# A change to a kernel

A Trainium2 kernel in Tile. Each change is traced through the code before it is run; then its result is given, and at the end why.

## The inputs

From the reference program:

~~~python
D_MODEL = 1024
BATCH = 1
SEQ = 512
DEPTH = 1
NSA_WIDTH = D_MODEL // 2
POOL_WIDTH = D_MODEL // 4
SGU_WIDTH = D_MODEL // 4
MIX_WIDTH = NSA_WIDTH + POOL_WIDTH + SGU_WIDTH
NSA_HEADS = 8
NSA_KV_GROUPS = 2
HEADS_PER_GROUP = NSA_HEADS // NSA_KV_GROUPS
HEAD_DIM = NSA_WIDTH // NSA_HEADS
KV_WIDTH = NSA_KV_GROUPS * HEAD_DIM
GATE_WIDTH = NSA_HEADS * 3
CMP_STRIDE = 16
CMP_LEN = 2 * CMP_STRIDE
CMP_HIDDEN = 2 * HEAD_DIM
SEL_BLOCK = 64
SEL_TOPK = 16
N_LOCAL_SEL = 2
SEL_RATIO = SEL_BLOCK // CMP_STRIDE
SEL_AGG = (1.0, 2.0, 2.0, 2.0, 1.0)
FORCE_SCORE = 1e9
WINDOW = 512
Q_BLOCK = 128
REL_BUCKETS = 32
REL_MAX_DIST = 1024
POOL_WINDOWS = (2, 4, 8, 16)
POOL_GROUPS = len(POOL_WINDOWS)
POOL_CH = POOL_WIDTH // POOL_GROUPS
SGU_GROUPS = 4
SGU_CH = SGU_WIDTH // SGU_GROUPS
SGU_CHUNK = 128
IN_WIDTHS = (NSA_WIDTH, KV_WIDTH, KV_WIDTH, KV_WIDTH, KV_WIDTH, KV_WIDTH, KV_WIDTH,
             GATE_WIDTH, POOL_WIDTH, SGU_WIDTH, SGU_WIDTH)
MEM_LEN = 256
def setup_inputs(seed: int = 0) -> dict:
    key = jax.random.key(seed)
    ks = iter(jax.random.split(key, 40))
    def nrm(shape, scale):
        return jax.random.normal(next(ks), shape, F32) * scale
    def gain(shape):
        return 1.0 + 0.1 * jax.random.normal(next(ks), shape, F32)
    L, D, H2 = DEPTH, D_MODEL, 2 * FFN_HIDDEN
    return {
        'x': nrm((BATCH, SEQ, D), 1.0),
        'mem': nrm((BATCH, MEM_LEN, D), 1.0),
        'rel_bias': nrm((REL_BUCKETS, NSA_HEADS), 0.2),
        'mix_norm_pre': gain((L, D)),
        'mix_norm_post': gain((L, D)),
        'w_in': nrm((L, D, IN_WIDTH), D ** -0.5),
        'cmp_pos': nrm((L, 2, CMP_LEN, HEAD_DIM), 0.1),
        'cmp_w1': nrm((L, 2, CMP_LEN, HEAD_DIM, CMP_HIDDEN), (CMP_LEN * HEAD_DIM) ** -0.5),
        'cmp_b1': nrm((L, 2, CMP_HIDDEN), 0.01),
        'cmp_w2': nrm((L, 2, CMP_HIDDEN, HEAD_DIM), CMP_HIDDEN ** -0.5),
        'cmp_b2': nrm((L, 2, HEAD_DIM), 0.01),
        'pool_w': nrm((L, POOL_GROUPS, POOL_CH, POOL_CH), POOL_CH ** -0.5),
        'pool_scale': gain((L, POOL_WIDTH)),
        'sgu_norm_g': gain((L, SGU_WIDTH)),
        'sgu_norm_b': nrm((L, SGU_WIDTH), 0.01),
        'sgu_w': nrm((L, SGU_GROUPS, SGU_CHUNK, SGU_CHUNK), SGU_CHUNK ** -0.5),
        'sgu_b': gain((L, SGU_GROUPS, SGU_CHUNK)),
        'w_out': nrm((L, MIX_WIDTH, D), MIX_WIDTH ** -0.5),
        'mem_norm_pre': gain((L, D)),
        'mem_norm_kv': gain((L, D)),
        'mem_norm_post': gain((L, D)),
        'w_mq': nrm((L, D, D), D ** -0.5),
        'w_mk': nrm((L, D, D), D ** -0.5),
        'w_mv': nrm((L, D, D), D ** -0.5),
        'w_mo': nrm((L, D, D), D ** -0.5),
        'ffn_norm_pre': gain((L, D)),
        'ffn_norm_post': gain((L, D)),
        'w_up': nrm((L, D, H2), D ** -0.5),
        'conv_w': nrm((L, CONV_WIDTH, H2), CONV_WIDTH ** -0.5),
        'conv_b': nrm((L, H2), 0.01),
        'w_down': nrm((L, FFN_HIDDEN, D), FFN_HIDDEN ** -0.5),
    }
def setup_inputs(seed=0):
    import zlib
    import numpy as np
    out = dict(_drawn_inputs(seed))
    spreads = {}
    factors = {'cmp_b1': 23.272, 'cmp_b2': 8.0, 'sgu_norm_b': 8.0, 'conv_b': 8.0}
    for name, (base, spread) in spreads.items():
        noise = np.random.default_rng([zlib.crc32(name.encode()), seed]).standard_normal(out[name].shape)
        drawn = base * np.exp(spread * noise) if base else spread * noise
        out[name] = __import__('jax').numpy.asarray(drawn.astype(out[name].dtype))
    for name, factor in factors.items():
        out[name] = (out[name] * factor).astype(out[name].dtype)
    return out
~~~

## The kernel

This version passes the check below. Parts that the changes do not touch are left out, as marked.

~~~python
import math
from contextlib import ExitStack
import numpy as np
import concourse.bass as bass
import concourse.tile as tile
from concourse import mybir
from concourse._compat import with_exitstack
F32 = mybir.dt.float32
F32R = mybir.dt.float32r
BF16 = mybir.dt.bfloat16
AF = mybir.ActivationFunctionType
OP = mybir.AluOpType
AX = mybir.AxisListType
PSUM = bass.MemoryType.PSUM
S, D, P = 512, 1024, 128
KT = D // P
TT = S // P
NH, HD = 8, 64
NCMP = S // 16 - 1
ML = 256
H2, FH = 5632, 2816
FT = FH // P
NBUCK = 32
XR = 640
EPS = 1e-6
BIG = 1e30
# ... lines 27 to 41 left out
def trunk_kernel(ctx, tc, x, mem, rel_bias, mix_norm_pre, mix_norm_post, w_in, cmp_pos, cmp_w1,
# ... lines 43 to 47 left out
    w_in, w_out, w_up, w_down = w_in[0], w_out[0], w_up[0], w_down[0]
    w_mq, w_mk, w_mv, w_mo = w_mq[0], w_mk[0], w_mv[0], w_mo[0]
    def pool_of(stack, name, bufs=1, **k):
        return stack.enter_context(tc.tile_pool(name=name, bufs=bufs, reuse_waits="tile", **k))
    def f(ap):
        return ap.bitcast(F32)
    def split(hi, lo, src, eng=None):
        lo_eng, hi_eng = eng if isinstance(eng, tuple) else (eng or nc.vector, None)
        return (nc.scalar.copy(hi, src) if hi_eng is None else hi_eng.tensor_copy(hi, src),
                lo_eng.tensor_tensor(lo, src, f(hi), OP.subtract))
# ... lines 58 to 62 left out
    def slot8(name, dt=F32):
        return mf.tile([P, 4, S], dt, name=name, tag="m8")
    def slot2(k, name, dt=F32):
        return mf.tile([P, S], dt, name=name, tag=f"m2{k}")
    def slot16(k, shape, name, dt=F32R):
        return rp.tile(shape, dt, name=name, tag=f"a{k}")
    ident = cst.tile([P, P], F32, name="ident")
    neghalf = cst.tile([P, 4], F32, name="neghalf")
    nc.vector.memset(neghalf, -0.5)
    tabA = cst.tile([P, P], F32, name="tabA")
    tabB = cst.tile([P, 89], F32, name="tabB")
    def small(name):
        return cst.tile([P, 4], F32, name=name, tag=name, bufs=4)
    def gain(dst, src):
        nc.sync.dma_start(dst, bass.AP(tensor=src.tensor, offset=src.offset, ap=[[0, P], [1, D]]))
        return dst
    def power(t, n):
        r = small("nr")[:, :n]
        nc.gpsimd.tensor_tensor(r, t, neghalf[:, :n], OP.pow)
        return r
    def norm_T(src, g, dst, i, junk, hn, pstile, parts=2):
        t = None
        for half in range(parts):
            ss = small("ss")[:, 0:1]
            n = D // parts
            c = slice(half * n, half * n + n)
            nc.scalar.activation(junk, src[:, c], AF.Square, accum_out=ss)
            t2 = small("nt")[:, 0:1]
            if half == 0:
                nc.vector.tensor_scalar(t2, ss, 1.0 / D, EPS, OP.mult, OP.add)
            else:
                nc.vector.scalar_tensor_tensor(t2, ss, 1.0 / D, t, OP.mult, OP.add)
            t = t2
        r = power(t, 1)
        for half in range(2):
            h = hn(half)
            c = slice(half * 512, half * 512 + 512)
            gc = g[half] if isinstance(g, list) else g[:, c]
            nc.vector.scalar_tensor_tensor(h, src[:, c], r, gc, OP.mult, OP.mult)
            pt = pstile()
            for k in range(4):
                tr = nc.tensor.transpose(pt[:, k, :], h[:, k * P:(k + 1) * P], ident)
            o = (slice(None), i // 2, slice(half * 4, half * 4 + 4), slice(i % 2 * P, i % 2 * P + P))
            done = split(dst[0][o], dst[1][o], pt)
        return (tr,) + done
    def post_first(o, g, y, junk):
        ss = small("ss")[:, 0:1]
        nc.scalar.activation(junk, o, AF.Square, accum_out=ss)
        t = small("nt2")[:, 0:1]
        nc.vector.tensor_scalar(t, ss, 1.0 / D, EPS, OP.mult, OP.add)
        nc.vector.tensor_tensor(y, o, g[:, 0:512], OP.mult)
        return t
    def post_second(o, g, y0, y1, t0, xs, junk, done=None):
        ss = small("s2")[:, 0:1]
        nc.scalar.activation(junk, o, AF.Square, accum_out=ss)
        nc.vector.tensor_tensor(y1, o, g[:, 512:1024], OP.mult)
        t = small("n2")[:, 0:1]
        nc.vector.scalar_tensor_tensor(t, ss, 1.0 / D, t0, OP.mult, OP.add)
        r = power(t, 1)
        for k, y in ((0, y0), (1, y1)):
            c = slice(k * 512, k * 512 + 512)
            nc.vector.scalar_tensor_tensor(xs[:, c], y, r, xs[:, c], OP.mult, OP.add)
            if done is not None:
                done(c)
    def raw_load(raw, parts, nk, half):
        ncol = sum(src.shape[1] for src in parts)
        rv = raw[:, :nk // 2 * ncol].rearrange("p (k c) -> p k c", k=nk // 2)
        c0 = 0
        for src in parts:
            w = src.shape[1]
            sr = src.rearrange("(k p) c -> p k c", p=P)
            nc.sync.dma_start(rv[:, :, c0:c0 + w], sr[:, half * nk // 2:(half + 1) * nk // 2, :])
            c0 += w
    def wload(parts, nk, ncol, pool=None, engs=(None, None), raws=None):
        pool = pool or wpool
        hi = pool.tile([P, 2048], F32R, name="wh")
        lo = pool.tile([P, 2048], F32R, name="wl")
        n = nk // 2 * ncol
        for half in range(2):
            raw = raws[half] if raws else wpool.tile([P, 1024], F32, name="wr", bufs=3)
            if not raws:
                raw_load(raw, parts, nk, half)
            split(hi[:, half * n:half * n + n], lo[:, half * n:half * n + n], raw[:, :n], engs[half])
        return (hi[:, :2 * n].rearrange("p (k c) -> p k c", k=nk),
                lo[:, :2 * n].rearrange("p (k c) -> p k c", k=nk))
    def mm3(o, lh, ll, rh, rl, first, last):
        nc.tensor.matmul(o, lh, rh, start=first, stop=False)
        nc.tensor.matmul(o, lh, rl, start=False, stop=False)
        nc.tensor.matmul(o, ll, rh, start=False, stop=last)
    def after(*insts):
        st = ExitStack()
        for i_ in insts:
            if i_ is not None:
                st.enter_context(tc.issue_after(i_.ins))
        return st
    FREE = (None,) * KT
    def chan(o, w, c0, act, h=None, pace=FREE):
        wh, wl = w
        ah, al = act
        hs = slice(None) if h is None else h
        for k in range(KT):
            with after(pace[k]):
                mm3(o, wh[:, k, c0:c0 + P], wl[:, k, c0:c0 + P], ah[:, hs, k, :], al[:, hs, k, :],
                    k == 0, k == KT - 1)
    def hv(o):
        return o.rearrange("p (h c) -> p h c", h=2)
    def chan_halves(jobs, act):
        for h in range(2):
            for o, w, c0 in jobs:
                chan(hv(o)[:, h], w, c0, act, h)
    def tokmm(o, act, i, w, kk, first, last, pace=FREE):
        h, c = i // 2, slice(i % 2 * P, i % 2 * P + P)
        for k in range(4):
            kt = kk * 4 + k
            with after(pace[k]):
                mm3(o, act[0][:, h, kt, c], act[1][:, h, kt, c], w[0][:, k, :], w[1][:, k, :],
                    first and k == 0, last and k == 3)
    def tokrow(o, act, i, ws, order, pace=FREE):
        for n, kk in enumerate(order):
            tokmm(o, act, i, ws[kk], kk, n == 0, n == 1, pace[n * 4:])
    def act_pair(pool, tag):
        return (pool.tile([P, 2, KT, 256], F32R, name=tag + "h", tag=tag + "h"),
                pool.tile([P, 2, KT, 256], F32R, name=tag + "l", tag=tag + "l"))
    mixn = slot8("mixn")
    mixs = [slot2(k, f"mixs{k}") for k in range(4)]
    hT = (slot16(0, [P, 2, KT, 256], "hTh"), slot16(1, [P, 2, KT, 256], "hTl"))
    with ExitStack() as at:
        att = pool_of(at, "att")
        ps = pool_of(at, "ps1", space=PSUM)
        def mm_tile():
            return ps.tile([P, S], F32, name="mm", tag="mm", bufs=2)
        def qk_tile(shape=(P, S)):
            return ps.tile(list(shape), F32, name="qk", tag="qk", bufs=3)
        def tp_tile():
            return ps.tile([P, 4, P], F32, name="tp", tag="tp", bufs=2)
        QA = [att.tile([P, 4, S], F32R, name=f"q{g}", tag=f"q{g}") for g in range(2)]
        Q = [QA[h // 4][:, h % 4, :] for h in range(NH)]
        KHL = [att.tile([P, 2, 2, S], F32R, name=f"khl{g}", tag=f"khl{g}") for g in range(2)]
        KH, KL = [k[:, 0] for k in KHL], [k[:, 1] for k in KHL]
        V = att.tile([P, TT, 2, 2, P], F32R, name="vall")
        KC = att.tile([P, 608], F32R, name="kc")
        CB = att.tile([P, NH, 32], F32, name="cb")
        scr2 = tc.dram_tile([NH, 16, XR // 16], F32, name="fscr2")
        VC = [att.tile([P, 4, P], F32R, name=f"vc{g}") for g in range(2)]
        G = att.tile([P, TT, 24], F32, name="gates")
        gx = att.tile([P, TT, 24], F32, name="gx")
        pc = att.tile([P, 2, 17], F32, name="pc")
        scr = tc.dram_tile([NH, XR], F32, name="fscr")
        with ExitStack() as p0:
            xp = pool_of(p0, "xp")
            xt = [xp.tile([P, D], F32, name=f"xt{i}") for i in range(TT)]
            grow = xp.tile([1, D], F32, name="grow")
            ones = xp.tile([1, P], F32, name="ones")
            nc.vector.memset(ones, 1.0)
            nc.scalar.dma_start(grow, mix_norm_pre)
            raws = [[xp.tile([P, D], F32, name=f"raw{a}{b}") for b in range(2)] for a in range(2)]
# ... lines 219 to 228 left out
            idi = xp.tile([P, P], mybir.dt.int32, name="idi")
            nc.gpsimd.iota(idi, pattern=[[1, P]], base=0, channel_multiplier=-1)
            nc.vector.tensor_scalar(ident, idi, 0.0, None, op0=OP.is_equal)
            junk = xp.tile([P, D], BF16, name="junk")
            gpre = [qk_tile(), ps.tile([P, S], F32, name="av", tag="av", bufs=1)]
            for half in range(2):
                nc.tensor.matmul(gpre[half], ones, grow[:, half * 512:half * 512 + 512], start=True, stop=True)
            def norm0(i):
                norm_T(xt[i], gpre, hT, i, junk,
                       lambda k: xp.tile([P, 512], F32, name="hn", tag="hn", bufs=2), tp_tile, 1)
# ... lines 239 to 245 left out
            smA = xp.tile([P, P], F32, name="smA")
            smB = xp.tile([89, P], F32, name="smB")
# ... lines 248 to 257 left out
            oh = xp.tile([64, XR], F32, name="oh")
            q.dma_start(oh, onehot)
            q.dma_start(pc, pconst)
            rb = xp.tile([64, 32], F32, name="rb")
# ... lines 262 to 264 left out
            rbn = xp.tile([64, 32], F32, name="rbn")
# ... lines 266 to 271 left out
            fs = xp.tile([32, XR], F32, name="fs")
# ... lines 273 to 277 left out
            fs2 = xp.tile([32, 16, XR // 16], F32, name="fs2")
# ... lines 279 to 284 left out
            nc.vector.memset(f(KC), 0.0)
        def q_load(g, pool=None):
            return wload([w_in[:, g * 256:(g + 1) * 256]], KT, 256, pool,
                         engs=(None, None if g else nc.gpsimd))
        def q_proj(g, w, pace=FREE * 2):
            for t in range(2):
                o = mm_tile()
                chan(hv(o), w, t * P, hT, None, pace[t * KT:])
                for s in range(2):
                    qh = Q[g * 4 + t * 2 + s]
                    src = o[s * 64:(s + 1) * 64, :]
                    nc.scalar.activation(qh[0:64, :], src, AF.Copy, scale=-0.125)
                    nc.vector.scalar_tensor_tensor(qh[64:128, :], src, -0.125, f(qh[0:64, :]),
                                                   OP.mult, OP.subtract)
        with ExitStack() as p1:
# ... lines 300 to 304 left out
            for kind in range(2):
                o = jobs[kind][0]
                b = cp.tile([P, 16, 2, NCMP], F32, name=f"bk{kind}")
# ... lines 308 to 327 left out
            for kind in range(2):
                w1 = []
                w1s = cmp_w1[0, kind].rearrange("(m two) d e -> (two d) m e", two=2)
                for m in range(2):
                    t_ = cp.tile([P, 1024], F32, name=f"w1_{kind}{m}")
# ... lines 333 to 341 left out
                if kind == 0:
                    h = cp.tile([P, 2, 32], F32, name="hk")
# ... lines 344 to 346 left out
                else:
                    for g in range(2):
                        h = cp.tile([P, 4, 32], F32, name=f"hv{g}")
# ... lines 350 to 354 left out
            w2k = cp.tile([P, P], F32, name="w2k")
            for j in range(2):
                nc.sync.dma_start(w2k[:, j * 64:(j + 1) * 64], cmp_w2[0, 0])
            w2v = cp.tile([P, 64], F32, name="w2v")
            nc.sync.dma_start(w2v, cmp_w2[0, 1])
            b2v = cp.tile([P, 64], F32, name="b2v")
            b2a = cmp_b2[0, 1:2, :]
            nc.sync.dma_start(b2v, bass.AP(tensor=b2a.tensor, offset=b2a.offset, ap=[[0, P], [1, 64]]))
            bm = cp.tile([P, 4], F32, name="bm")
            nc.vector.memset(bm, 0.0)
            for h in range(4):
                nc.vector.memset(bm[32 * h:32 * h + 32, h:h + 1], 1.0)
            po = mm_tile()[:, :64]
            nc.tensor.matmul(po, w2k, hid[0].rearrange("p g c -> p (g c)"), start=True, stop=True)
            kc = cp.tile([P, 2, 32], F32, name="kc")
            nc.vector.tensor_scalar(kc, po.rearrange("p (g c) -> p g c", g=2), tabB[:, 88:89], None, OP.add)
            for g in range(2):
                split(KC[:, 96 + 256 * g:128 + 256 * g], KC[:, 224 + 256 * g:256 + 256 * g], kc[:, g])
            for g in range(2):
                po = mm_tile()[:, :64]
                nc.tensor.matmul(po, hid[1 + g].rearrange("p h c -> p (h c)"), w2v, start=True, stop=True)
                vt = cp.tile([P, 64], F32, name=f"vt{g}")
                nc.vector.tensor_tensor(vt, po, b2v, OP.add)
                vb = cp.tile([P, 4, 64], F32, name=f"vb{g}")
                nc.vector.tensor_tensor(vb, vt[:, None, :].to_broadcast([P, 4, 64]),
                                        bm[:, :, None].to_broadcast([P, 4, 64]), OP.mult)
                split(VC[g][:, :, 0:64], VC[g][:, :, 64:128], vb)
            q_proj(0, w_q)
        with ExitStack() as p2:
            pp = pool_of(p2, "pp", 2)
            GV = G.rearrange("p i (h b) -> p i h b", b=3)
            sa_ = scr if isinstance(scr, bass.AP) else scr[:]
            MT, PC = {}, {}
            def load_bias(g):
                for p_ in range(2):
                    m = pp.tile([P, 2, S], F32, name="mbias", tag="mbias", bufs=2)
                    nc.sync.dma_start(m, bass.AP(tensor=sa_.tensor, offset=sa_.offset + (4 * g + 2 * p_) * XR,
                                                 ap=[[1, P], [XR, 2], [1, S]]))
                    MT[g, p_] = m
            def cmp_attention(g):
                ct = qk_tile()
                for h in range(4):
                    for hl in range(2):
                        c0 = 256 * g + 128 * hl + 96 - 32 * h
                        nc.tensor.matmul(ct, KC[:, c0:c0 + P], Q[g * 4 + h],
                                         start=h + hl == 0, stop=h + hl == 4)
                sc = pp.tile([P, TT, 4, 32], F32, name="sc", bufs=1)
                cs = sc.rearrange("p i h c -> p (i h c)")
                nc.scalar.copy(cs, ct)
                pcs = qk_tile((P, TT, P))
                for i in range(TT):
                    nc.tensor.transpose(pcs[:, i, :], cs[:, i * P:(i + 1) * P], ident)
                pcs = pcs.rearrange("p i (h c) -> p i h c", h=4)
                nc.gpsimd.memset(sc, BIG)
                for i in range(TT):
                    n = min(8 * i + 7, NCMP)
                    mb = CB[:, g * 4:g * 4 + 4, 8 * i + 7 - n:8 * i + 7][:, :, ::-1]
                    nc.vector.tensor_tensor(sc[:, i, :, :n], pcs[:, i, :, :n], mb, OP.add)
                nm = pp.tile([P, 16], F32, name="nm")
                scf = sc.rearrange("p i h c -> p (i h) c")
                nc.vector.tensor_reduce(nm, scf, AX.X, OP.min)
                nc.vector.tensor_scalar(nm, nm, 1e29, None, OP.min)
                nc.vector.tensor_tensor(scf, scf, nm[:, :, None].to_broadcast([P, 16, 32]), OP.subtract)
                nc.scalar.activation(sc, sc, AF.Exp, scale=-1.0)
                sm = pp.tile([P, TT, 4], F32, name="sms")
                smf = sm.rearrange("p i h -> p (i h)")
                nc.vector.tensor_reduce(smf, scf, AX.X, OP.add)
                nc.vector.tensor_scalar(smf, smf, 1.0, None, OP.max)
                nc.vector.reciprocal(smf, smf)
                return sc, sm
            def cmp_second(g, sc, sm):
                scf = sc.rearrange("p i h c -> p (i h) c")
                smf = sm.rearrange("p i h -> p (i h)")
                nc.vector.tensor_tensor(sm, sm, GV[:, :, g * 4:g * 4 + 4, 0], OP.mult)
                nc.vector.tensor_tensor(scf, scf, smf[:, :, None].to_broadcast([P, 16, 32]), OP.mult)
                pt = tp_tile()
                for i in range(TT):
                    nc.tensor.transpose(pt[:, i, :], sc[:, i].rearrange("p h c -> p (h c)"), ident)
                PC[g] = (pp.tile([P, TT, P], F32R, name="pch", tag="pch", bufs=1),
                         pp.tile([P, TT, P], F32R, name="pcl", tag="pcl", bufs=1))
                split(PC[g][0], PC[g][1], pt)
            def v_proj():
                ws = [wload([w_in[kk * 512:kk * 512 + 512, 896:1024],
                             w_in[kk * 512:kk * 512 + 512, 1152:1304]], 4, 280, engs=(nc.gpsimd, nc.gpsimd))
                      for kk in range(2)]
                for i in range(TT):
                    o = mm_tile()
                    tokrow(o[:, :280], hT, i, ws, (0, 1))
                    src = o[:, :256].rearrange("p (b g d) -> p b g d", b=2, g=2)
                    nc.scalar.copy(V[:, i, :, :, 0:64], src)
                    nc.vector.tensor_tensor(V[:, i, :, :, 64:128], src, f(V[:, i, :, :, 0:64]), OP.subtract)
                    nc.vector.tensor_copy(gx[:, i, :], o[:, 256:280])
                nc.scalar.activation(G, gx, AF.Exp, scale=-1.0)
                nc.vector.tensor_scalar(G, G, 1.0, None, OP.add)
                nc.vector.reciprocal(G.rearrange("p a b -> p (a b)"), G.rearrange("p a b -> p (a b)"))
            steps, AV = [], {}
            def scores(i, g, hp):
                n = P * (i + 1)
                nm = pp.tile([P, 2, 2], F32, name="anm", bufs=3)
                sm = pp.tile([P, 2, 2], F32, name="asm", bufs=3)
                pr = []
                for h_ in range(2):
                    hh = g * 4 + hp * 2 + h_
                    lq = Q[hh][:, i * P:(i + 1) * P]
                    pb = pp.tile([P, 2, S], F32, name="pb", bufs=6)
                    pr.append(pb)
                    ob = []
                    if i < 2:
                        o = qk_tile((P, 2, n))
                        nc.tensor.matmul(o, lq, KH[g][:, :, :n], start=True, stop=False)
                        nc.tensor.matmul(o, lq, KL[g][:, :, :n], start=False, stop=True)
                        ob = [o[:, 0, :], o[:, 1, :]]
                    else:
                        for br in range(2):
                            o = qk_tile((P, n))
                            nc.tensor.matmul(o, lq, KH[g][:, br, :n], start=True, stop=False)
                            nc.tensor.matmul(o, lq, KL[g][:, br, :n], start=False, stop=True)
                            ob.append(o)
                    for br in range(2):
                        mb = MT[g, hp][:, h_, 0:n][:, ::-1]
                        nc.vector.tensor_tensor_reduce(pb[:, br, :n], ob[br], mb, 1.0, BIG,
                                                       OP.add, OP.min, accum_out=nm[:, h_, br:br + 1])
                        nc.scalar.activation(pb[:, br, :n], pb[:, br, :n], AF.Exp,
                                             bias=nm[:, h_, br:br + 1], scale=-1.0,
                                             accum_out=sm[:, h_, br:br + 1])
                smf = sm.rearrange("p h b -> p (h b)")
                nc.vector.tensor_scalar(smf, smf, 1.0, None, OP.max)
                nc.vector.reciprocal(smf, smf)
                return pr, sm
            def gate(i, g, hp, pr, sm):
                n = P * (i + 1)
                for h_ in range(2):
                    hh = g * 4 + hp * 2 + h_
                    for br in range(2):
                        nc.gpsimd.tensor_scalar(pr[h_][:, br, :n], pr[h_][:, br, :n], sm[:, h_, br:br + 1],
                                                GV[:, i, hh, 1 + br:2 + br], OP.mult, OP.mult)
                return pr
            def values(i, g, hp, pr):
                if hp == 0:
                    AV[g] = ps.tile([P, 4, P], F32, name="av", tag="av", bufs=1)
                av = AV[g]
                for j in range(i + 1):
                    pt = tp_tile()
                    for br in range(2):
                        for h_ in range(2):
                            tr = nc.tensor.transpose(pt[:, br * 2 + h_, :],
                                                     pr[h_][:, br, j * P:(j + 1) * P], ident)
                    steps.append(tr)
                    th = pp.tile([P, 4 * P], F32R, name="pth")
                    tl = pp.tile([P, 4 * P], F32R, name="ptl")
                    split(th, tl, pt.rearrange("p h q -> p (h q)"))
                    ao = av[:, 2 * hp:2 * hp + 2, :]
                    for br in range(2):
                        lv = V[:, j, br, g, :]
                        c = slice(br * 256, br * 256 + 256)
                        nc.tensor.matmul(ao, lv, th[:, c], start=(hp == 0 and j == 0 and br == 0), stop=False,
                                         skip_group_check=True)
                        nc.tensor.matmul(ao, lv, tl[:, c], start=False, stop=False, skip_group_check=True)
                if hp == 0:
                    return
                for h in range(4):
                    for w_ in PC[g]:
                        nc.tensor.matmul(av[:, h, :], VC[g][:, h, :], w_[:, i, :], start=False,
                                         stop=(h == 3 and w_ is PC[g][1]), skip_group_check=True)
                at_ = pp.tile([P, 4, P], F32, name="avt", tag="avt", bufs=1)
                nc.scalar.copy(at_, av)
                for s in range(2):
                    nc.vector.tensor_tensor(mixn[s * 64:s * 64 + 64, 2 * g:2 * g + 2, i * P:(i + 1) * P],
                                            at_[0:64, s::2, :], at_[64:128, s::2, :], OP.add)
            def attention(i, g, ahead={}):
                for hp in range(2):
                    key = (i, g, hp)
                    ps_ = ahead[key] if key in ahead else scores(*key)
                    values(*key, gate(*key, *ps_))
            def spread(a, b, n):
                at = [a + (b - a) * k / n for k in range(n)]
                return [steps[min(int(20 * u), len(steps) - 1)] if u > 0 else None for u in at]
            def tp4():
                return mm_tile().rearrange("p (a b) -> p a b", a=4)
            def q_one():
                q_proj(1, q_load(1))
            sp = pool_of(p2, "sp")
            sgg = sp.tile([P, 256], F32, name="sgg")
            sgb = sp.tile([P, 256], F32, name="sgb")
            wsg, wsT = [mixs[k].rearrange("p (h s) -> p h s", h=4) for k in (2, 3)]
            uv = sp.tile([P, TT, 512], F32, name="uv")
            vn = uv[:, :, 256:512]
            def sgu_ws():
                for t_, s_ in ((sgg, sgu_norm_g), (sgb, sgu_norm_b)):
                    nc.sync.dma_start(t_, bass.AP(tensor=s_.tensor, offset=s_.offset, ap=[[0, P], [1, 256]]))
                nc.sync.dma_start(wsg, sgu_w[0].rearrange("h t s -> t h s"))
                nc.gpsimd.affine_select(wsg, wsg, pattern=[[0, 4], [-1, P]], compare_op=OP.is_ge, fill=0.0,
                                        base=0, channel_multiplier=1)
                pt = tp_tile()
                for h in range(4):
                    nc.tensor.transpose(pt[:, h, :], wsg[:, h, :], ident)
                nc.scalar.copy(wsT, pt)
            def sgu_in():
                ws = [wload([w_in[kk * 512:kk * 512 + 512, 1560:2072]], 4, 512, engs=(None, nc.gpsimd))
                      for kk in range(2)]
                for i in range(TT):
                    o = mm_tile()
                    tokrow(o, hT, i, ws, (0, 1))
                    nc.scalar.copy(uv[:, i, :], o)
            def pool_in():
                w = wload([w_in[:, 1304:1560]], KT, 256, engs=(nc.gpsimd, nc.gpsimd))
                pace = spread(0.6, 1.0, 16)
                for t in range(2):
                    o = mm_tile()
                    chan(hv(o), w, t * P, hT, None, pace[t * KT:])
                    nc.scalar.copy(mixs[t], o)
            def sgu_gate():
                nc.scalar.activation(uv, uv, AF.Gelu_apprx_tanh)
                mv = sp.tile([P, TT, 2], F32, name="mv")
                st = sp.tile([P, TT, 6], F32, name="st")
                for i in range(TT):
                    nc.vector.bn_stats(st[:, i, :], vn[:, i, :])
                    nc.vector.bn_aggr(mv[:, i, :], st[:, i, :])
                vr = sp.tile([P, TT], F32, name="vr")
                nc.vector.tensor_scalar(vr, mv[:, :, 1], EPS, None, OP.add)
                rs = power(vr, TT)
                for i in range(TT):
                    nc.vector.tensor_scalar(vn[:, i, :], vn[:, i, :], mv[:, i, 0:1], rs[:, i:i + 1],
                                            OP.subtract, OP.mult)
                nc.gpsimd.tensor_tensor(vn, vn, sgg[:, None, :].to_broadcast([P, TT, 256]), OP.mult)
                nc.gpsimd.tensor_tensor(vn, vn, sgb[:, None, :].to_broadcast([P, TT, 256]), OP.add)
            def sgu_mix():
                for h in range(4):
                    ov = mm_tile()[:, :256].rearrange("p (n c) -> p n c", n=TT)
                    c = slice(h * 64, (h + 1) * 64)
                    nc.tensor.matmul(ov, wsT[:, h, :], vn[:, :, c], start=True, stop=True)
                    nc.vector.scalar_tensor_tensor(uv[:, :, c], ov, tabA[:, 36 + h:37 + h], uv[:, :, c],
                                                   OP.add, OP.mult)
                for c in range(2):
                    pt = tp4()
                    for i in range(TT):
                        nc.tensor.transpose(pt[:, i, :], uv[:, i, c * P:(c + 1) * P], ident)
                    nc.scalar.copy(mixs[2 + c], pt.rearrange("p a b -> p (a b)"))
            def pool_mix():
                pw = sp.tile([P, 2, P], F32, name="pw")
                nc.gpsimd.memset(pw, 0.0)
                for gi in range(4):
                    r = (gi % 2) * 64
                    nc.sync.dma_start(pw[r:r + 64, gi // 2, r:r + 64], pool_w[0, gi])
                sa, sb = [sp.tile([P, 16 + S], F32, name=n_) for n_ in ("sa", "sb")]
                for z in (sa, sb):
                    nc.gpsimd.memset(z[:, 0:16], 0.0)
                ptmp = sp.tile([P, 16], F32, name="ptmp")
                def shift_add(dst, a_, d, r):
                    nc.gpsimd.tensor_tensor(dst[r, 16:], a_[r, 16:], a_[r, 16 - d:16 + S - d], OP.add)
                hip = slice(64, P)
                allp = slice(0, P)
                for t in range(2):
                    pf = mixs[t]
                    nc.gpsimd.tensor_tensor(sa[:, 17:], pf[:, 1:], pf[:, :S - 1], OP.add)
                    nc.gpsimd.tensor_copy(sa[:, 16:17], pf[:, 0:1])
                    if t == 1:
                        shift_add(sb, sa, 2, allp)
                        shift_add(sa, sb, 4, allp)
                    shift_add(sb, sa, 8 if t else 2, hip)
                    nc.vector.tensor_copy(sa[hip, 16:], sb[hip, 16:])
                    nc.vector.tensor_tensor(ptmp, sa[:, 16:32], pc[:, t, 1:17], OP.mult)
                    nc.vector.tensor_tensor(sb[:, 16:32], ptmp, pf[:, 0:16], OP.subtract)
                    nc.vector.scalar_tensor_tensor(sb[:, 32:], sa[:, 32:], pc[:, t, 0:1], pf[:, 16:],
                                                   OP.mult, OP.subtract)
                    o = mm_tile()
                    nc.tensor.matmul(o, pw[:, t, :], sb[:, 16:], start=True, stop=True)
                    nc.scalar.activation(mixs[t], o, AF.Identity, scale=tabA[:, 34 + t:35 + t])
            def mem_rows():
                mt = att.tile([P, 2, D], F32, name="mt", tag="q0")
                gk = att.tile([P, 2, D], F32, name="gk", tag="khl0")
                gain(gk[:, 0], mem_norm_kv)
                for i in range(2):
                    nc.sync.dma_start(mt[:, i], mem[i * P:(i + 1) * P, :])
                    norm_T(mt[:, i], gk[:, 0], mn, i, gk[:, 1, 0:512],
                           lambda k: mt[:, i, k * 512:k * 512 + 512], tp4)
            mn2 = slot16(0, [P, 2, 1, KT, ML], "mn")
            km2 = slot16(1, [P, 2, KT, ML], "km")
            mn = (mn2[:, 0], mn2[:, 1])
            km = (km2[:, 0], km2[:, 1])
            def mem_keys():
                for c in range(4):
                    w = wload([w_mk[:, c * 256:(c + 1) * 256]], KT, 256, engs=(nc.gpsimd, None))
                    o = mm_tile()
                    for t in range(2):
                        chan(o[:, t * 256:(t + 1) * 256], w, t * P, mn, 0)
                    ov = o.rearrange("p (t m) -> p t m", t=2)
                    split(km[0][:, 2 * c:2 * c + 2, :], km[1][:, 2 * c:2 * c + 2, :], ov)
            load_bias(0)
            ahead = {k: scores(*k) for k in ((0, 0, 0), (0, 0, 1), (1, 0, 0))}
            cmp0 = cmp_attention(0)
            v_proj()
            cmp_second(0, *cmp0)
            attention(0, 0, ahead)
            attention(1, 0, ahead)
            attention(2, 0)
            attention(3, 0)
            q_one()
            sgu_in()
            load_bias(1)
            cmp_second(1, *cmp_attention(1))
            sgu_ws()
            pool_in()
            attention(0, 1)
            mem_rows()
            attention(1, 1)
            sgu_gate()
            attention(2, 1)
            attention(3, 1)
            pool_mix()
            sgu_mix()
            mem_keys()
    xpool = pool_of(ctx, "xpool")
    bact = pool_of(ctx, "bact")
    xt = [xpool.tile([P, D], F32, name=f"xr{i}") for i in range(TT)]
    for i in range(TT):
        nc.sync.dma_start(xt[i], x[i * P:(i + 1) * P, :])
    junk = xpool.tile([P, 512], BF16, name="junk2")
    ps = pool_of(ctx, "ps3", space=PSUM)
    def tb_tile():
        return ps.tile([P, 4, P], F32, name="tb", tag="tb", bufs=2)
    def mmb():
        return ps.tile([P, S], F32, name="mb", tag="mb", bufs=6)
    with ExitStack() as pm:
        gp = pool_of(pm, "gp")
        aact = pool_of(pm, "aact")
        def gtile(src):
            return gain(gp.tile([P, D], F32, name="gain", tag="gain", bufs=2), src)
        def mix_block(act, wsrc, gpo, gn, nxt, engs=(None, None)):
            ys = slot8("y")
            t0 = [None] * TT
            o4 = [mmb() for _ in range(TT)]
            for n, kk in enumerate((1, 0)):
                w = wload([wsrc[kk * 512:kk * 512 + 512, 0:512]], 4, 512, engs=engs)
                for i in range(TT):
                    tokmm(o4[i], act, i, w, kk, n == 0, n == 1)
            for i in range(TT):
                t0[i] = post_first(o4[i], gpo, ys[:, i, :], junk)
            ends = []
            with ExitStack() as px:
                wx = pool_of(px, "wx")
                ws_ = {kk: wload([wsrc[kk * 512:kk * 512 + 512, 512:1024]], 4, 512, wx if kk else None)
                       for kk in (1, 0)}
                for i in range(TT):
                    o = mmb()
                    prev = ends[i - 2][0] if i >= 2 else None
                    tokrow(o, act, i, ws_, (1, 0), FREE[:5] + (prev,) + FREE[:2])
                    post_second(o, gpo, ys[:, i, :], slot2(i % 2, "pn"), t0[i], xt[i], junk)
                    ends.append(norm_T(xt[i], gn, nxt, i, junk, lambda k: slot2(2 + k, "hn2"), tb_tile))
            return ends
        mixh, mixl = act_pair(bact, "bact")
        for k in range(4):
            split(mixh[:, :, 4 + k, :], mixl[:, :, 4 + k, :], hv(mixs[k]))
        for i in range(TT):
            o = (slice(None), i // 2, slice(0, 4), slice(i % 2 * P, i % 2 * P + P))
            split(mixh[o], mixl[o], mixn[:, :, i * P:i * P + P])
        h2 = act_pair(aact, "aact")
        mix_block((mixh, mixl), w_out, gtile(mix_norm_post), gtile(mem_norm_pre), h2)
        with ExitStack() as p3:
            mp = pool_of(p3, "mp")
            vmh = mp.tile([P, 2, D], F32R, name="vmh")
            vml = mp.tile([P, 2, D], F32R, name="vml")
            for half in range(2):
                ws = [wload([w_mv[kk * 512:kk * 512 + 512, half * 512:half * 512 + 512]], 4, 512)
                      for kk in range(2)]
                for i in range(2):
                    o = mmb()
                    tokrow(o, mn, i, ws, (0, 1))
                    c = slice(half * 512, half * 512 + 512)
                    split(vmh[:, i, c], vml[:, i, c], o)
            qmh, qml = act_pair(bact, "bact")
            def q_evac(o, ct):
                nc.scalar.activation(qmh[:, :, ct, :], hv(o), AF.Copy, scale=-1.0 / 16)
                nc.vector.scalar_tensor_tensor(qml[:, :, ct, :], hv(o), -1.0 / 16, f(qmh[:, :, ct, :]),
                                               OP.mult, OP.subtract)
            jobs = []
            for c in range(2):
# ... lines 732 to 745 left out
            for u, (half, hp) in enumerate(units):
                pb = pball[:, u]
                nm = mp.tile([P, 2, 2], F32, name="mnm", tag="mnm", bufs=2)
                sm = mp.tile([P, 2, 2], F32, name="msm", tag="msm", bufs=2)
                for ii in range(2):
                    c = slice(ii * P, ii * P + P)
                    o = ps.tile([P, 2, ML], F32, name="mb", tag="mb", bufs=6)
# ... lines 753 to 766 left out
            for u, (half, hp) in enumerate(units):
# ... lines 768 to 779 left out
                for h_ in range(2):
                    h = hp * 2 + h_
                    o = ps.tile([P, 2, 256], F32, name="mb", tag="mb", bufs=6)
# ... lines 783 to 793 left out
        ends = mix_block(oT, w_mo, gtile(mem_norm_post), gtile(ffn_norm_pre), h3, (nc.gpsimd, nc.gpsimd))
    def post(o, a, nn):
        c = slot2(nn % 4, "cv")
        nc.scalar.activation(c, o, AF.Identity, bias=tabA[:, 40 + a:41 + a], scale=tabB[:, 44 + a:45 + a])
        nc.vector.scalar_tensor_tensor(c[:, 1:], o[:, :S - 1], tabB[:, a:a + 1], c[:, 1:], OP.mult, OP.add)
        nc.vector.scalar_tensor_tensor(c[:, 2:], o[:, :S - 2], tabA[:, 84 + a:85 + a], c[:, 2:],
                                       OP.mult, OP.add)
        return c
    def glu(cg, cvl, j):
        nc.scalar.activation(cg, cg, AF.Gelu_apprx_tanh)
        nc.vector.tensor_tensor(cvl, cg, cvl, OP.mult)
        split(gTh[:, j, :], gTl[:, j, :], cvl)
    def up_load(jp, b, pool=None):
        return wload([w_up[:, b * FH + jp * 256:b * FH + jp * 256 + 256]], KT, 256, pool)
# ... lines 808 to 817 left out
    gTh = fp.tile([P, FT, S], F32R, name="gTh")
    gTl = fp.tile([P, FT, S], F32R, name="gTl")
    gfin = gain(fp.tile([P, D], F32, name="gfin"), ffn_norm_post)
    for jp in range(FT // 2):
        cg = {}
        for b in range(2):
# ... lines 824 to 827 left out
            for t in range(2):
                o = ready.get((jp, b, t))
                if o is None:
                    o = mmb()
                    chan(hv(o), w, t * P, h3)
                c = post(o, b * FT + jp * 2 + t, t * 2 + b)
                if b:
                    glu(cg[t], c, jp * 2 + t)
                else:
                    cg[t] = c
    ys = slot8("yf")
    t0 = [None] * TT
    for half in range(2):
        o4 = [mmb() for _ in range(TT)]
        k0 = 0
        for nk in (4, 4, 4, 4, 2, 4):
            w = wload([w_down[k0 * P:(k0 + nk) * P, half * 512:half * 512 + 512]], nk, 512)
            for i in range(TT):
                for k in range(nk):
                    kt = k0 + k
                    c = slice(i * P, i * P + P)
                    mm3(o4[i], gTh[:, kt, c], gTl[:, kt, c], w[0][:, k, :], w[1][:, k, :],
                        kt == 0, kt == FT - 1)
                if kt == FT - 1:
                    if half == 0:
                        t0[i] = post_first(o4[i], gfin, ys[:, i, :], junk)
                    else:
                        post_second(o4[i], gfin, ys[:, i, :], slot2(i, "pn"), t0[i], xt[i], junk,
                                    lambda c: nc.sync.dma_start(out[i * P:(i + 1) * P, c], xt[i][:, c]))
            k0 += nk
_INS = ['x', 'mem', 'rel_bias', 'mix_norm_pre', 'mix_norm_post', 'w_in', 'cmp_pos', 'cmp_w1', 'cmp_b1',
        'cmp_w2', 'cmp_b2', 'pool_w', 'pool_scale', 'sgu_norm_g', 'sgu_norm_b', 'sgu_w', 'sgu_b', 'w_out',
        'mem_norm_pre', 'mem_norm_kv', 'mem_norm_post', 'w_mq', 'w_mk', 'w_mv', 'w_mo', 'ffn_norm_pre',
        'ffn_norm_post', 'w_up', 'conv_w', 'conv_b', 'w_down']
def kernel(**inputs):
# ... lines 863 to 866 left out
    def add(name, a):
        a = np.ascontiguousarray(a)
        arrays[f"in_{name}_dram"] = a
        args.append(nc.dram_tensor(f"in_{name}_dram", a.shape, mybir.dt.from_np(a.dtype),
                                   kind="ExternalInput").ap())
    for name in _INS:
        add(name, inputs[name])
    oh, pc = host_consts()
    add("onehot", oh)
    add("pconst", pc)
    args.append(nc.dram_tensor("out_0_dram", (1, S, D), F32, kind="ExternalOutput").ap())
    with tile.TileContext(nc, schedule_with_timeline_sim=True) as tc:
# ... lines 879 to 882 left out
~~~

## The check

Each version is built for the chip and then run in the instruction-level simulator with its race detector on. The run must end, and the outputs must be finite and agree with the reference within bounds. A version can fail by a data race, a semaphore race, a deadlock, NaN or inf, wrong values, a read of memory that it has not written, or a refusal by the build. The simulator fills memory that was never written with NaN and refuses most reads of bytes that still belong to an earlier tile. Tile gives a tile its slot at its first write; tiles of one tag take their slots in the order in which the code first writes them, while other ready work may be reordered; a deadlock over slots is found when the kernel is built.

## Change 1, to the kernel above

~~~diff
--- before.py
+++ after.py
@@ -643,6 +643,8 @@
             load_bias(0)
             ahead = {k: scores(*k) for k in ((0, 0, 0), (0, 0, 1), (1, 0, 0))}
             cmp0 = cmp_attention(0)
+            sgu_in()
+            sgu_gate()
             v_proj()
             cmp_second(0, *cmp0)
             attention(0, 0, ahead)
@@ -650,15 +652,14 @@
             attention(2, 0)
             attention(3, 0)
             q_one()
-            sgu_in()
             load_bias(1)
-            cmp_second(1, *cmp_attention(1))
+            cmp1 = cmp_attention(1)
+            cmp_second(1, *cmp1)
             sgu_ws()
             pool_in()
+            mem_rows()
             attention(0, 1)
-            mem_rows()
             attention(1, 1)
-            sgu_gate()
             attention(2, 1)
             attention(3, 1)
             pool_mix()
~~~

### Trace

1. The diff, in order.
 - Hunk 1 adds `sgu_in()` and `sgu_gate()` between `cmp_attention(0)` and `v_proj()`. They touch tags `wh`, `wl`, `wr`, `mm`, `nr`, and the tiles `uv`, `mv`, `st`, `vr`, `sgg`, `sgb`.
 - Hunk 2a removes `sgu_in()` after `q_one()`.
 - Hunk 2b names the result `cmp1` and passes it to `cmp_second(1, *cmp1)`.
 - Hunk 2c moves `mem_rows()` before `attention(0, 1)`. It touches tags `q0`, `khl0`, `a0` (`mn2`), `mm`, `ss`, `nt`, `nr`.
 - Hunk 2d removes `sgu_gate()` after `attention(1, 1)`. `sgu_ws()` stays after `cmp_second(1, ...)`.

2. `sgu_in` early: are its inputs written? It reads `w_in` columns 1560:2072 and `hT`. `hT` is created by `slot16(0, ...)` and `slot16(1, ...)`; `norm0(i)` passes it as `dst` to `norm_T`, and the projection `q_proj(0, w_q)` already reads it earlier. Each of two loads has 4*512 = 2048 columns, the width of `wh`. For i = 0, 1, 3, `tokrow(o, hT, i, ws, (0, 1))` fills a [128, 512] fp32 PSUM tile, 2 KiB, one bank, and `nc.scalar.copy(uv[:, i, :], o)` drains it. `uv` is created above the call sequence. The two `wh` pairs are used by all four rows, then `v_proj` asks for the next two in code order. Closed by that order of first writes and last reads.

3. `sgu_gate` early, first half. `nc.scalar.activation(uv, uv, AF.Gelu_apprx_tanh)` follows the four copies, so all of `uv` is written. `bn_stats(st[:, i, :], vn[:, i, :])` takes 256 columns, and `bn_aggr` writes `mv[:, i, :]`. `vr` is written from `mv[:, :, 1]`, and `power(vr, TT)` reads `neghalf[:, :4]`, set by the early memset. `tensor_scalar` then normalises `vn` in place with `mv` and `rs`. Every read here has an earlier write.

4. `sgu_gate` early, last two lines:
 `nc.gpsimd.tensor_tensor(vn, vn, sgg[:, None, :].to_broadcast([P, TT, 256]), OP.mult)`
 `nc.gpsimd.tensor_tensor(vn, vn, sgb[:, None, :].to_broadcast([P, TT, 256]), OP.add)`
 Who writes `sgg` and `sgb`? `sgg = sp.tile([P, 256], F32, name="sgg")` is only symbolic. The printed writer is in `sgu_ws`: `for t_, s_ in ((sgg, sgu_norm_g), (sgb, sgu_norm_b)): nc.sync.dma_start(t_, ...)`. The names are local to the `p2` block, whose lines are all printed, so the omitted parts cannot hold another writer.

5. Is the write traced before the read? Before the change the order was `sgu_ws()`, `pool_in()`, `attention(0, 1)`, `mem_rows()`, `attention(1, 1)`, `sgu_gate()`: write first. After it the order is `sgu_in()`, `sgu_gate()`, `v_proj()`, four attentions, `q_one()`, `load_bias(1)`, the second compressed attention, `sgu_ws()`: read first. Dependencies follow tracing order, so the gpsimd reads have no read-after-write edge to the DMA. At best the later DMA is a write-after-read successor. No scheduler reordering can make the read depend on it.

6. What do the bytes hold? A tile gets its slot at its first write, so `sgg` has no data of its own at the multiply. All 128 x 256 fp32 values are unwritten, or belong to whatever occupied those bytes in the released pool of `p1`. The simulator would refuse the latter, and unwritten memory is NaN. With NaN, `vn` would go on through `sgu_mix` into `mixs[2]`, `mixs[3]` and the output, but the illegal read comes first.

7. `mem_rows` earlier. `mt` takes tag `q0`, whose former tile `QA[0]` is last read by `scores` for g = 0 in `attention(3, 0)`; `gk` takes `khl0`, also last read there. Both precede it. `mn2` replaces `hTh` in `a0`; the last readers of `hT` are `q_one`, `sgu_in`, `v_proj` and `pool_in`, all traced before `mem_rows`. No slot cycle appears: no reader of the old tiles follows it.

8. `cmp1 = cmp_attention(1)` returns the same `(sc, sm)` that was star-expanded before; `sc` has one buffer and `cmp_second(0)` finished with it earlier. `pool_in` keeps `spread(0.6, 1.0, 16)` with 2*(1+2+3+4) = 20 entries in `steps`, the same count as before. Both close.

9. Weighing: one fault stands, and on every schedule: `sgu_gate` consumes `sgg` and `sgb` before `sgu_ws` loads them. The forecast is a read of unwritten memory. A NaN in an output is the next symptom in line, and a build-time objection to a tile without a slot is less likely.

Verdict before the run: it reads memory that it has not written, or goes out of bounds (chance of passing: 3 in 100).

### Result

The version read memory that it had not written, or went out of bounds.

~~~text
RuntimeError: Attempt to read data for sbuf tensor sgg_678 (id: 94) accessed memory that's potentially conflicting with
  - fs_269 (line 272, id: 70)
  - fs2_277 (line 278, id: 71)
~~~

## Trying a fix

Steps 4 to 6 found it: `sgg_678` is the unwritten `sgg`; `fs_269` and `fs2_277` are earlier tiles on those bytes. A repair must load both vectors before `sgu_gate` multiplies. Moving the loads inside it keeps the early call; `sgb` is mended alike.

~~~diff
--- before.py
+++ after.py
@@ -541,6 +541,4 @@
             vn = uv[:, :, 256:512]
             def sgu_ws():
-                for t_, s_ in ((sgg, sgu_norm_g), (sgb, sgu_norm_b)):
-                    nc.sync.dma_start(t_, bass.AP(tensor=s_.tensor, offset=s_.offset, ap=[[0, P], [1, 256]]))
                 nc.sync.dma_start(wsg, sgu_w[0].rearrange("h t s -> t h s"))
                 nc.gpsimd.affine_select(wsg, wsg, pattern=[[0, 4], [-1, P]], compare_op=OP.is_ge, fill=0.0,
@@ -565,4 +563,6 @@
                     nc.scalar.copy(mixs[t], o)
             def sgu_gate():
+                for t_, s_ in ((sgg, sgu_norm_g), (sgb, sgu_norm_b)):
+                    nc.sync.dma_start(t_, bass.AP(tensor=s_.tensor, offset=s_.offset, ap=[[0, P], [1, 256]]))
                 nc.scalar.activation(uv, uv, AF.Gelu_apprx_tanh)
                 mv = sp.tile([P, TT, 2], F32, name="mv")
~~~

Both DMAs are now traced before the two Pool instructions that read their tiles, so Tile makes the reads wait, and the first writes claim the bytes of `fs` and `fs2` after their last uses. No tile or byte is added. The remaining risk is a semaphore fault from the early `sgu_in` or `mem_rows`, hidden so far; the printed order of `wh`, `mm`, `q0` and `a0` shows no cycle, so a pass is likely. Chance of passing: 86 in 100.

The patched version passed the check.

The run confirms the cause and shows no second fault behind it; the patched version was not run on a chip. The patch cures the fault, because both loads are now traced before the multiply and the add that read them. It adds no order beyond that and gives up no part of the change. The loop could equally stand in the call list before `sgu_in()`; that was not run.

## Why change 1 failed

The check's statement gives the rule: a version can fail by a read of memory that it has not written, and most reads of bytes that still belong to an earlier tile are refused. Before the change, `sgu_ws()` stood ahead of `sgu_gate()` in the call list, and that order alone protected the multiply and the add.

A chip would be harmed too: by the code, the multiply would use old bytes instead of `sgu_norm_g`, and no error need appear (not run).

The trace in hindsight. The forecast was right. Steps 4 and 5 decided it, and both hold.

Step 6 is false in "whatever occupied those bytes in the released pool of `p1`": the message names `fs` and `fs2`, which are tiles of `xp`, opened in `p0`. The result also bears on that step's open choice between unwritten memory and another tile's bytes: at least some are the latter.

Step 2 is false in "For i = 0, 1, 3": the loop in `sgu_in` is `for i in range(TT)` with `TT` = 4, so it also runs i = 2, and all four rows of `uv` are written; this does not change the forecast. Step 2 leaned on slot order in `wpool`, whose buffer count is in left-out lines.

The patched version keeps the early `sgu_in()` and `sgu_gate()` and the earlier `mem_rows()`, and its pass bears out the trace in finding no other fault in those moves.

To carry over. When a call is moved earlier in a traced sequence, list every tile its body reads, find the code that writes the bytes read, and see that it is still traced before the read. Include small gain and offset tiles loaded by a sibling function that stayed behind.
